# A change to a kernel

A Trainium2 kernel in Tile for eight cores. Each change is traced through the code before it is run; then its result is given, and at the end why.

## The inputs

From the reference program:

~~~python
D_MODEL = 1024
BATCH = 1
SEQ = 1024
DEPTH = 2
N_MIXERS = 2
EXPAND = 2
D_INNER = EXPAND * D_MODEL
A_CHUNK = 128
A_GROUPS = 8
A_GROUP_DIM = D_INNER // A_GROUPS
B_HEADDIM = 64
B_HEADS = D_INNER // B_HEADDIM
B_GROUPS = 8
B_HEADS_PER_GROUP = B_HEADS // B_GROUPS
B_STATE = 128
B_CONV = 4
B_CHUNK = 128
B_GN = B_GROUPS * B_STATE
B_CONV_DIM = D_INNER + 2 * B_GN
B_IN_DIM = D_INNER + B_CONV_DIM + B_HEADS
N_A_LAYERS = (DEPTH + 1) // N_MIXERS
N_B_LAYERS = DEPTH // N_MIXERS
NORM_EPS = 1e-6
LN_EPS = 1e-5
kernel_name = "hybrid_sgu_ssd_interleaved"
_drawn_inputs = setup_float32
def setup_float32(seed: int = 0) -> dict:
    key = jax.random.key(0)
    ks = jax.random.split(key, 20)
    f32 = jnp.float32
    nA, nB = N_A_LAYERS, N_B_LAYERS
    x = jax.random.normal(ks[0], (BATCH, SEQ, D_MODEL), f32)
    norm_w = 1.0 + 0.02 * jax.random.normal(ks[1], (DEPTH, D_MODEL), f32)
    final_norm_w = 1.0 + 0.02 * jax.random.normal(ks[2], (D_MODEL,), f32)
    a_w_in = jax.random.normal(ks[3], (nA, D_MODEL, 3 * D_INNER), f32) * D_MODEL ** -0.5
    a_ln_w = 1.0 + 0.02 * jax.random.normal(ks[4], (nA, D_INNER), f32)
    a_ln_b = 0.02 * jax.random.normal(ks[5], (nA, D_INNER), f32)
    a_w_s = jax.random.normal(ks[6], (nA, A_GROUPS, A_CHUNK, A_CHUNK), f32) * A_CHUNK ** -0.5
    a_b_s = 1.0 + 0.1 * jax.random.normal(ks[7], (nA, A_GROUPS, A_CHUNK), f32)
    a_w_out = jax.random.normal(ks[8], (nA, D_INNER, D_MODEL), f32) * D_INNER ** -0.5
    b_w_in = jax.random.normal(ks[9], (nB, D_MODEL, B_IN_DIM), f32) * D_MODEL ** -0.5
    b_conv_w = jax.random.normal(ks[10], (nB, B_CONV, B_CONV_DIM), f32) * B_CONV ** -0.5
    b_conv_b = 0.02 * jax.random.normal(ks[11], (nB, B_CONV_DIM), f32)
    dt0 = jnp.exp(jax.random.uniform(ks[12], (nB, B_HEADS), f32, np.log(1e-3), np.log(1e-1)))
    b_dt_bias = dt0 + jnp.log(-jnp.expm1(-dt0))
    b_a_log = jnp.log(jax.random.uniform(ks[13], (nB, B_HEADS), f32, 1.0, 16.0))
    b_d_skip = 1.0 + 0.1 * jax.random.normal(ks[14], (nB, B_HEADS), f32)
    b_norm_w = 1.0 + 0.02 * jax.random.normal(ks[15], (nB, D_INNER), f32)
    b_w_out = jax.random.normal(ks[16], (nB, D_INNER, D_MODEL), f32) * D_INNER ** -0.5
    return {"x": x, "norm_w": norm_w, "final_norm_w": final_norm_w,
            "a_w_in": a_w_in, "a_ln_w": a_ln_w, "a_ln_b": a_ln_b, "a_w_s": a_w_s, "a_b_s": a_b_s,
            "a_w_out": a_w_out,
            "b_w_in": b_w_in, "b_conv_w": b_conv_w, "b_conv_b": b_conv_b, "b_dt_bias": b_dt_bias,
            "b_a_log": b_a_log, "b_d_skip": b_d_skip, "b_norm_w": b_norm_w, "b_w_out": b_w_out}
def setup_float32(seed=0):
    import zlib
    import numpy as np
    out = dict(_drawn_inputs(seed))
    spreads = {}
    factors = {'final_norm_w': 2.783,
     'a_ln_w': 7.191,
     'a_ln_b': 6.761,
     'b_conv_b': 3.19,
     'b_norm_w': 4.342}
    for name, (base, spread) in spreads.items():
        noise = np.random.default_rng([zlib.crc32(name.encode()), seed]).standard_normal(out[name].shape)
        drawn = base * np.exp(spread * noise) if base else spread * noise
        out[name] = __import__('jax').numpy.asarray(drawn.astype(out[name].dtype))
    for name, factor in factors.items():
        out[name] = (out[name] * factor).astype(out[name].dtype)
    return out
def setup_inputs():
    return {k: jnp.asarray(v).astype(jnp.bfloat16) for k, v in setup_float32(0).items()}
~~~

## The kernel

This version passes the check below.

~~~python
import concourse.bass as bass
from concourse import mybir
ALL = ("core_a", "core_b", "hbm")
BF = mybir.dt.bfloat16
F32 = mybir.dt.float32
AF = mybir.ActivationFunctionType
OP = mybir.AluOpType
ET = mybir.EngineType
AX = mybir.AxisListType
PIECES = [(0, 256), (256, 256), (512, 256), (768, 256)]
def input_shard_spec():
    return {
        "x": (None, ALL, None),
        "a_w_out": (None, None, ALL),
        "b_w_out": (None, None, ALL),
    }
def kernel(tc, ins, outs):
    nc = tc.nc
    out = outs[0]
    V, S, G, T = nc.vector, nc.scalar, nc.gpsimd, nc.tensor
    import contextlib
    with contextlib.ExitStack() as st:
        pool = st.enter_context(tc.sbuf_pool(name="sb", bufs=1))
        wk = st.enter_context(tc.sbuf_pool(name="wk", bufs=3))
        ps = st.enter_context(tc.psum_pool(name="ps", bufs=1))
        def sb(name, shape, dt=BF):
            return pool.tile(shape, dt, name=name)
        def pmm(w=512):
            t = ps.tile([128, 512], F32, name="mm", tag="mm", bufs=4)
            return t
        xt = sb("xt", [128, 1024])
        nc.sync.dma_start(out=xt[:, 0:512], in_=ins["x"][0][:, 0:512])
        nwr = sb("nwr", [8, 128])
        nc.scalar.dma_start(out=nwr[:], in_=ins["norm_w"][0].rearrange("(k p) -> k p", p=128))
        nc.scalar.dma_start(out=xt[:, 512:1024], in_=ins["x"][0][:, 512:1024])
        S.preload_act_table_set("natural_log_exp_and_others")
        pid = nc.sync.partition_id()
        Q = nc.sync
        wv = sb("wv", [128, 8, 256])
        wzu = sb("wzu", [128, 8, 512])
        wao = sb("wao", [128, 16, 128])
        wz = sb("wz", [128, 8, 260])
        wxb = sb("wxb", [128, 8, 512])
        fwb = sb("fwb", [128, 128])
        wbo = sb("wbo", [128, 16, 128])
        awin = ins["a_w_in"][0].rearrange("(k p) n -> p k n", p=128)
        bwin = ins["b_w_in"][0].rearrange("(k p) n -> p k n", p=128)
        Q.dma_start(out=wv[:], in_=awin[:, :, bass.ds(pid * 256 + 4096, 256)])
        stg = sb("stg", [32, 128])
        rows = {}
        nr = [0]
        def prow(name, ap, n, pat=None):
            rows[name] = nr[0]
            d = stg[nr[0]:nr[0] + n, :]
            Q.dma_start(out=d, in_=ap)
            nr[0] += n
        def two(ap):
            return ap.rearrange("(i p) -> i p", p=128)
        wsr = sb("wsr", [128, 128])
        Q.dma_start(out=wsr[:], in_=ins["a_w_s"][0, bass.ds(pid, 1)].rearrange("o t s -> (o t) s"))
        lnbb = sb("lnbb", [128, 256])
        Q.dma_start(out=lnbb[:], in_=ins["a_ln_b"][:, bass.ds(pid * 256, 256)].to_broadcast([128, 256]))
        bsr = sb("bsr", [1, 128])
        Q.dma_start(out=bsr[:], in_=ins["a_b_s"][0, bass.ds(pid, 1), :])
        prow("lnw", two(ins["a_ln_w"][0, bass.ds(pid * 256, 256)]), 2)
        prow("nw1", two(ins["norm_w"][1, bass.ds(pid * 128, 128)]), 1)
        for tap in range(4):
            prow(f"cwx{tap}", two(ins["b_conv_w"][0, tap, bass.ds(pid * 256, 256)]), 2)
        Q.dma_start(out=wzu[:, :, 0:256], in_=awin[:, :, bass.ds(pid * 256, 256)])
        Q.dma_start(out=wzu[:, :, 256:512], in_=awin[:, :, bass.ds(pid * 256 + 2048, 256)])
        prow("cwB", ins["b_conv_w"][0, :, bass.ds(pid * 128 + 2048, 128)], 4)
        prow("cwC", ins["b_conv_w"][0, :, bass.ds(pid * 128 + 3072, 128)], 4)
        prow("cbx", two(ins["b_conv_b"][0, bass.ds(pid * 256, 256)]), 2)
        prow("cbB", two(ins["b_conv_b"][0, bass.ds(pid * 128 + 2048, 128)]), 1)
        prow("cbC", two(ins["b_conv_b"][0, bass.ds(pid * 128 + 3072, 128)]), 1)
        bnwb = sb("bnwb", [128, 256])
        NR = nr[0]
        hv = sb("hv", [128, 3, 4])
        def loadsA():
            V.memset(wao[0:1, 0, 0:1], 0.0)
            V.memset(wz[0:1, 0, 0:1], 0.0)
            Q.dma_start(out=wao[:], in_=ins["a_w_out"][0].rearrange("(k p) n -> p k n", p=128))
            Q.dma_start(out=wz[:, :, 0:256], in_=bwin[:, :, bass.ds(pid * 256, 256)])
            Q.dma_start(out=wz[:, :, 256:260], in_=bwin[:, :, bass.ds(pid * 4 + 6144, 4)])
            for i, nme in enumerate(("b_dt_bias", "b_a_log", "b_d_skip")):
                Q.dma_start(out=hv[:, i, :], in_=ins[nme][:, bass.ds(pid * 4, 4)].to_broadcast([128, 4]))
        def loadsB(part):
            if part == 0:
                V.memset(wxb[0:1, 0, 256:512], 0.0)
                Q.dma_start(out=wxb[:, :, 256:384], in_=bwin[:, :, bass.ds(pid * 128 + 4096, 128)])
                Q.dma_start(out=wxb[:, :, 384:512], in_=bwin[:, :, bass.ds(pid * 128 + 5120, 128)])
            else:
                V.memset(wxb[0:1, 0, 0:256], 0.0)
                Q.dma_start(out=wxb[:, :, 0:256], in_=bwin[:, :, bass.ds(pid * 256 + 2048, 256)])
        def loadsC():
            V.memset(fwb[0:1, 0:1], 0.0)
            V.memset(wbo[0:1, 0, 0:1], 0.0)
            V.memset(bnwb[0:1, 0:1], 0.0)
            Q.dma_start(out=bnwb[:], in_=ins["b_norm_w"][:, bass.ds(pid * 256, 256)].to_broadcast([128, 256]))
            Q.dma_start(out=fwb[:], in_=ins["final_norm_w"][bass.ds(pid * 128, 128)].unsqueeze(0).to_broadcast([128, 128]))
            Q.dma_start(out=wbo[:], in_=ins["b_w_out"][0].rearrange("(k p) n -> p k n", p=128))
        ident = sb("ident", [128, 128])
        ones = sb("ones", [128, 128])
        um = sb("um", [128, 128])
        t1m = sb("t1m", [128, 128])
        mhalf = sb("mhalf", [128, 16], F32)
        V.memset(ones[:], 1.0)
        V.memset(mhalf[:], -0.5)
        eps6 = sb("eps6", [128, 1], F32)
        V.memset(eps6[:], 1e-6)
        G.affine_select(out=um[:], in_=ones[:], compare_op=OP.is_ge, fill=0.0, base=0, pattern=[[1, 128]], channel_multiplier=-1)
        G.affine_select(out=ident[:], in_=um[:], compare_op=OP.is_ge, fill=0.0, base=0, pattern=[[-1, 128]], channel_multiplier=1)
        G.affine_select(out=t1m[:], in_=ones[:], compare_op=OP.is_gt, fill=0.0, base=0, pattern=[[-1, 128]], channel_multiplier=1)
        def warm(n):
            wrm = pmm()
            for _ in range(n):
                T.matmul(wrm[:].rearrange("p (a b) -> p a b", a=4), ones[:], ones[:].unsqueeze(1).to_broadcast([128, 4, 128]), start=True, stop=True)
        warm(5)
        NP = len(PIECES)
        xnT = [sb(f"xnT{h}", [128, 8, 4, 128]) for h in range(2)]
        x2 = sb("x2", [128, 8, 128])
        rall = sb("rall", [128, 8, 130])
        stg_all = sb("stg_all", [128, 8, 8, 6], F32)
        gA = [sb(f"gA{p}", [128, 8, 2, n]) for p, (t0, n) in enumerate(PIECES)]
        hst = [sb(f"hst{p}", [128, 8, n // 128], F32) for p, (t0, n) in enumerate(PIECES)]
        late = [sb(f"late{p}", [128, 8 * (n // 128) * 130]) for p, (t0, n) in enumerate(PIECES)]
        hnP = [late[p][:, 0:8 * n].rearrange("p (r t) -> p r t", r=8) for p, (t0, n) in enumerate(PIECES)]
        gB = gA
        fin = [late[p][:].rearrange("p (r c d) -> p r c d", r=8, d=130) for p, (t0, n) in enumerate(PIECES)]
        shared = [x2, rall, stg_all, *xnT, *gA, *hst, *late]
        with tc.collective(replica_groups=[list(range(8))], shared_outs=[t[:] for t in shared], sems=len(shared) + 4 * NP) as cc:
            semit = iter(cc.sems)
            def send(dst, src, pat, repeat=True):
                s = next(semit)
                kw = {"repeat": pat} if repeat else {"rearrange": pat}
                inc = cc.remote_dma_broadcast_einops(dst, src, remote_sem=s, **kw)
                cc.wait_inc(s, inc, acquire=[dst])
            def rsqrt(dst, src, n, scale, eps):
                t = wk.tile([128, 16], F32, name="rsq", tag="rsq", bufs=4)
                G.tensor_scalar(out=t[:, 0:n], in0=src, scalar1=scale, scalar2=eps, op0=OP.mult, op1=OP.add)
                G.tensor_tensor(out=dst, in0=t[:, 0:n], in1=mhalf[:, 0:n], op=OP.pow)
            with tc.manual_schedule(engines={ET.PE, ET.DVE, ET.Activation, ET.Pool}):
                program(locals())
def program(L):
    class N:
        pass
    o = N()
    o.__dict__.update(L)
    nc, tc, out, V, S, G, T, wk, ps, sb, pmm, send, rsqrt = (o.nc, o.tc, o.out, o.V, o.S, o.G, o.T, o.wk, o.ps, o.sb, o.pmm, o.send, o.rsqrt)
    xt, wv, wzu, wao, wz, wxb, wbo = o.xt, o.wv, o.wzu, o.wao, o.wz, o.wxb, o.wbo
    ident, ones, um, t1m = o.ident, o.ones, o.um, o.t1m
    xnT, x2, stg_all, gA, hst, hnP, gB, fin, rows = o.xnT, o.x2, o.stg_all, o.gA, o.hst, o.hnP, o.gB, o.fin, o.rows
    NP = len(PIECES)
    def bk(kind, shape, dt):
        w = 1024 if dt == BF else 512
        a = ps.tile([128, w], dt, name="bk" + kind, tag="bk" + kind, bufs=1)
        n = 1
        for d in shape[1:]:
            n *= d
        a = a[0:shape[0], 0:n]
        if len(shape) == 3:
            a = a.rearrange("p (a b) -> p a b", b=shape[2])
        return a
    eps6 = o.eps6
    sq = wk.tile([128, 8, 128], BF, name="ot", tag="ot", bufs=6)[:].rearrange("p a b -> p (a b)")
    ss = sb("ss", [128, 5], F32)
    S.activation(sq[:, 0:512], xt[:, 0:512], AF.Square, scale=1.0 / 32, accum_out=ss[:, 0:1])
    S.activation(sq[:, 512:1024], xt[:, 512:1024], AF.Square, scale=1.0 / 32, accum_out=ss[:, 1:2])
    xnl = [sb(f"xnl{h}", [128, 512]) for h in range(2)]
    tps_ = []
    nw0 = sb("nw0", [128, 8])
    for h in range(2):
        tp = bk(('sm', 'tr')[h], [128, 512], BF)
        for k in range(4):
            T.transpose(tp[:, k * 128:(k + 1) * 128], xt[:, (h * 4 + k) * 128:(h * 4 + k + 1) * 128], ident[:])
        if h == 0:
            tpn = bk('st', [128, 8], BF)
            T.transpose(tpn, o.nwr[:], ident[0:8, 0:8])
            V.tensor_copy(nw0[:], tpn)
        for j in (0, 2):
            xq = xnl[h][:].rearrange("p (k t) -> p k t", k=4)[:, j:j + 2]
            V.tensor_tensor(out=xq, in0=tp.rearrange("p (k t) -> p k t", k=4)[:, j:j + 2], in1=nw0[:, h * 4 + j:h * 4 + j + 2].unsqueeze(2).to_broadcast([128, 2, 128]), op=OP.mult)
            send(xnT[h][:, :, j:j + 2, :], xq, "R p k t -> S p R k t")
    rmsg = sb("rmsg", [128, 130])
    rall = o.rall
    S.activation(ss[:, 2:3], ss[:, 0:1], AF.Identity, bias=eps6[:])
    S.activation(ss[:, 3:4], ss[:, 1:2], AF.Ln, bias=ss[:, 2:3])
    S.activation(ss[:, 4:5], ss[:, 3:4], AF.Exp, scale=-0.5)
    S.activation(rmsg[:, 128:130].bitcast(F32), ss[:, 1:2], AF.Identity, bias=ss[:, 2:3])
    dgx = sb("dgx", [128, 128])
    V.tensor_scalar(out=dgx[:], in0=ident[:], scalar1=ss[:, 4:5], scalar2=None, op0=OP.mult)
    o.warm(5)
    rps = bk('st', [128, 128], F32)
    T.matmul(rps, ones[:], dgx[:], start=True, stop=True)
    V.tensor_copy(rmsg[:, 0:128], rps)
    send(rall[:].bitcast(F32), rmsg[:].bitcast(F32), "R p c -> S p R c")
    NR = o.NR
    wsT = sb("wsT", [128, 128])
    Ct = sb("Ct", [128, 2, 128])
    def aconst():
        tpw = bk('y', [128, 128], BF)
        T.transpose(tpw, o.wsr[:], ident[:])
        V.tensor_tensor(out=wsT[:], in0=tpw, in1=um[:], op=OP.mult)
    def aconst2():
        for i in range(2):
            cps = bk(('sm', 'st')[i], [128, 128], F32)
            T.matmul(cps, o.lnbb[:, i * 128:(i + 1) * 128], wsT[:], start=True, stop=False)
            T.matmul(cps, ones[0:1, :], o.bsr[:], start=False, stop=True)
            S.copy(Ct[:, i, :], cps)
    rws = {}
    def rscale(p):
        t = wk.tile([128, 8, 128], BF, name="ot", tag="ot", bufs=6)
        R = rall[:, 2 * p:2 * p + 2, 0:128]
        G.tensor_tensor(out=t[:, 0:2, :], in0=R, in1=wsT[:].unsqueeze(1).to_broadcast([128, 2, 128]), op=OP.mult)
        for i in range(2):
            G.tensor_tensor(out=t[:, 2 + 2 * i:4 + 2 * i, :], in0=R, in1=Ct[:, i, :].unsqueeze(1).to_broadcast([128, 2, 128]), op=OP.mult)
        rws[p] = t
    vraw = sb("vraw", [128, 8, 256])
    vhat = sb("vhat", [128, 8, 256])
    st_l = sb("st_l", [128, 8, 6], F32)
    def vmm(p, b, ks):
        for c_ in range(2):
            for k in ks:
                T.matmul(p[:, c_ * 256:(c_ + 1) * 256], xnT[k // 4][:, b * 2 + c_, k % 4, :], wv[:, k, :], start=(k == 0 and c_ == 0), stop=(k == 7), skip_group_check=True)
    def vev(p, b):
        for c_ in range(2):
            V.bn_stats(st_l[:, b * 2 + c_, :], p[:, c_ * 256:(c_ + 1) * 256])
        S.copy(vraw[:, 2 * b:2 * b + 2, :], p[:].rearrange("p (c d) -> p c d", c=2))
    o.warm(2)
    pv_ = [pmm() for _ in range(4)]
    for ks in ((0, 1), (2, 3)):
        for b in range(4):
            vmm(pv_[b], b, ks)
        if ks[0] == 0:
            aconst()
    aconst2()
    rscale(0)
    def pv(name, i=0):
        c = rows[name] + i
        return prm[:, c:c + 1]
    dg = sb("dg", [128, 4, 4, 128])
    def mkdg(ct):
        for tap in range(4):
            col = pv(f"cwx{tap}", ct) if ct < 2 else pv("cwB" if ct == 2 else "cwC", tap)
            V.tensor_scalar(out=dg[:, ct, tap, :], in0=ident[:], scalar1=col, scalar2=None, op0=OP.mult)
    prm = sb("prm", [128, NR], F32)
    for b in range(4):
        vmm(pv_[b], b, range(4, 8))
        vev(pv_[b], b)
    send(stg_all[:], st_l[:], "R p c s -> S p R c s")
    send(x2[:], xt[:].rearrange("p (s d) -> p s d", s=8), "R p S d -> S p R d", repeat=False)
    S.preload_act_table(AF.Silu)
    o.loadsA()
    def params():
        tps = bk('tr', [128, NR], BF)
        T.transpose(tps, o.stg[0:NR, :], ident[0:NR, 0:NR])
        V.tensor_copy(prm[:], tps)
    mv = sb("mv", [128, 8, 2], F32)
    rv = sb("rv", [128, 8], F32)
    vq = sb("vq", [128, 8], F32)
    def lnA(a, b):
        for c in range(a, b):
            V.bn_aggr(mv[:, c, :], stg_all[:, :, c, :])
        V.scalar_tensor_tensor(out=vq[:, a:b].unsqueeze(2), in0=rall[:, a:b, 128:130].bitcast(F32), scalar=1e-5, in1=mv[:, a:b, 1:2], op0=OP.mult, op1=OP.add)
        G.tensor_tensor(out=rv[:, a:b], in0=vq[:, a:b], in1=o.mhalf[:, 0:b - a], op=OP.pow)
    def lnV(p):
        for c in (2 * p, 2 * p + 1):
            V.tensor_scalar(out=vhat[:, c, :], in0=vraw[:, c, :], scalar1=mv[:, c, 0:1], scalar2=rv[:, c:c + 1], op0=OP.subtract, op1=OP.mult)
    zus = {}
    def zu(p, mid=None):
        t0, n = PIECES[p]
        c0, ncn = t0 // 128, n // 128
        zs = wk.tile([128, 2, n], BF, name="zsA", tag="zsA", bufs=2)
        us = wk.tile([128, 2, n], BF, name="usA", tag="usA", bufs=2)
        zus[p] = us
        qs = []
        for ct in range(4):
            q = pmm()
            qs.append(q)
            for k in range(8):
                T.matmul(q[:, 0:n].rearrange("p (c t) -> p c t", t=128), wzu[:, k, ct * 128:(ct + 1) * 128], xnT[k // 4][:, c0:c0 + ncn, k % 4, :], start=(k == 0), stop=(k == 7))
            if ct < 2:
                V.tensor_tensor(out=zs[:, ct, :].rearrange("p (c t) -> p c t", t=128), in0=q[:, 0:n].rearrange("p (c t) -> p c t", t=128), in1=rall[:, c0:c0 + ncn, 0:128], op=OP.mult)
                S.activation(zs[:, ct, :], zs[:, ct, :], AF.Silu)
                if ct == 1 and mid:
                    mid()
            else:
                V.tensor_tensor(out=us[:, ct - 2, :], in0=q[:, 0:n], in1=zs[:, ct - 2, :], op=OP.mult)
    def mix(p):
        t0, n = PIECES[p]
        c0, ncn = t0 // 128, n // 128
        us = zus[p]
        gsrc = wk.tile([128, 2, n], BF, name="gsA", tag="gsA", bufs=3)
        for i in range(2):
            q = pmm()
            for c in range(ncn):
                T.matmul(q[:, c * 128:(c + 1) * 128], vhat[:, c0 + c, i * 128:(i + 1) * 128], rws[p][:, c, :], start=True, stop=True)
            m = wk.tile([128, n], BF, name="mA", tag="mA", bufs=2)
            V.scalar_tensor_tensor(out=m[:].rearrange("p (c t) -> p c t", t=128), in0=q[:, 0:n].rearrange("p (c t) -> p c t", t=128), scalar=pv("lnw", i), in1=rws[p][:, 2 + 2 * i:4 + 2 * i, :], op0=OP.mult, op1=OP.add)
            V.tensor_tensor(out=gsrc[:, i, :], in0=m[:], in1=us[:, i, :], op=OP.mult)
        send(gA[p][:], gsrc[:], "R p i t -> S p R i t")
    hb = sb("hb", [128, 1024])
    hsqs, hrs, Rbs = {}, {}, {}
    def aout(p):
        t0, n = PIECES[p]
        c0, ncn = t0 // 128, n // 128
        q = pmm()
        for c in range(ncn):
            T.matmul(q[:, c * 128:(c + 1) * 128], x2[:, c0 + c, :], ident[:], start=(c == 0), stop=False, skip_group_check=True)
        for k in range(16):
            T.matmul(q[:, 0:n], wao[:, k, :], gA[p][:, k // 2, k % 2, :], start=False, stop=(k == 15), skip_group_check=True)
        hw = wk.tile([128, n], BF, name="hw", tag="hw", bufs=2)
        V.tensor_scalar(out=hw[:], in0=q[:, 0:n], scalar1=pv("nw1"), scalar2=None, op0=OP.mult)
        hsq = wk.tile([128, n], BF, name="hsq", tag="hsq", bufs=2)
        S.activation(hsq[:], q[:, 0:n], AF.Square)
        S.copy(hb[:, t0:t0 + n], q[:, 0:n])
        hsqs[p] = hsq
        send(hnP[p], hw[:], "R p t -> S p R t")
    def hsum(p):
        t0, n = PIECES[p]
        ncn = n // 128
        sp = bk('sm', [128, 4], F32)
        for c in range(ncn):
            T.matmul(sp[:, c:c + 1], hsqs[p][:, c * 128:(c + 1) * 128], ones[:, 0:1], start=True, stop=True)
        hl = wk.tile([128, 4], F32, name="hl", tag="hl", bufs=2)
        V.tensor_copy(hl[:, 0:ncn], sp[:, 0:ncn])
        send(hst[p][:], hl[:, 0:ncn], "R p c -> S p R c")
    def hrstd(p):
        t0, n = PIECES[p]
        ncn = n // 128
        hss = wk.tile([128, 4], F32, name="hss", tag="hss", bufs=2)
        V.tensor_reduce(out=hss[:, 0:ncn], in_=hst[p][:].rearrange("p r c -> p c r"), axis=AX.X, op=OP.add)
        hr = wk.tile([128, 4], F32, name="hr", tag="hr", bufs=4)
        rsqrt(hr[:, 0:ncn], hss[:, 0:ncn], ncn, 1.0 / 1024, 1e-6)
        hrs[p] = [hr, None]
    def hdg(p):
        t0, n = PIECES[p]
        hr = hrs[p][0]
        dgr = wk.tile([128, n], BF, name="dgr", tag="dgr", bufs=2)
        for c in range(n // 128):
            V.tensor_scalar(out=dgr[:, c * 128:(c + 1) * 128], in0=ident[:], scalar1=hr[:, c:c + 1], scalar2=None, op0=OP.mult)
        hrs[p][1] = dgr
    def hR(p):
        t0, n = PIECES[p]
        rp = pmm()
        T.matmul(rp[:, 0:n], ones[:], hrs[p][1][:], start=True, stop=True)
        Rb = wk.tile([128, n], F32, name="Rb", tag="Rb", bufs=4)
        S.copy(Rb[:], rp[:, 0:n])
        Rbs[p] = Rb
    def bconst():
        hvf = sb("hvf", [128, 3, 4], F32)
        V.tensor_copy(hvf[:], o.hv[:])
        dsk = sb("dsk", [128, 2], F32)
        for i in range(2):
            G.tensor_copy(dsk[0:64, i:i + 1], hvf[0:64, 2, 2 * i:2 * i + 1])
            G.tensor_copy(dsk[64:128, i:i + 1], hvf[64:128, 2, 2 * i + 1:2 * i + 2])
        dgD = sb("dgD", [128, 2, 128])
        for i in range(2):
            G.tensor_scalar(out=dgD[:, i, :], in0=ident[:], scalar1=dsk[:, i:i + 1], scalar2=None, op0=OP.mult)
        o.hvf, o.dgD = hvf, dgD
    def mid0():
        params()
        lnA(0, 2)
        lnV(0)
    zu(0, mid0)
    lnA(2, 4)
    rscale(1)
    mix(0)
    o.loadsB(0)
    lnV(1)
    mkdg(0)
    zu(1)
    lnA(4, 6)
    rscale(2)
    mix(1)
    o.loadsB(1)
    lnV(2)
    mkdg(1)
    bconst()
    zu(2)
    lnA(6, 8)
    rscale(3)
    mix(2)
    lnV(3)
    mkdg(2)
    mkdg(3)
    aout(0)
    zu(3)
    hsum(0)
    mix(3)
    aout(1)
    hrstd(0)
    hdg(0)
    aout(2)
    hsum(1)
    hR(0)
    hvf, dgD = o.hvf, o.dgD
    pre = sb("pre", [128, 4, 1028])
    V.memset(pre[:, :, 0:3], 0.0)
    prev = sb("prev", [128, 256], F32)
    prevb = sb("prevb", [128, 256])
    prevb7 = sb("prevb7", [128, 256])
    one1 = sb("one1", [128, 1], F32)
    V.memset(one1[:], 1.0)
    nA = sb("nA", [128, 4], F32)
    st = [dict() for _ in range(NP)]
    chs = [dict() for _ in range(8)]
    def zdt(p, c):
        D = st[p]
        if c == 0:
            D["z"] = wk.tile([128, 2, 256], BF, name="zB", tag="zB", bufs=2)
            D["zr"] = wk.tile([128, 2, 256], BF, name="zr", tag="zr", bufs=2)
            D["dtr"] = wk.tile([128, 2, 4], F32, name="dtr", tag="dtr", bufs=2)
        q = pmm()
        for k in range(8):
            T.matmul(q[:, 0:260], hnP[p][:, k, c * 128:(c + 1) * 128], wz[:, k, :], start=(k == 0), stop=(k == 7))
        rc = hrs[p][0][:, c:c + 1]
        V.scalar_tensor_tensor(out=D["dtr"][:, c, :], in0=q[:, 256:260], scalar=rc, in1=hvf[:, 0, :], op0=OP.mult, op1=OP.add)
        S.activation(D["zr"][:, c, :], q[:, 0:256], AF.Copy, scale=rc)
    def dts(p):
        D = st[p]
        m4 = 8
        def w4(name, k=1, dt=F32):
            return wk.tile([128, m4 * k], dt, name=name, tag=name, bufs=2)
        D["w4"] = w4
        D["dflat"] = dflat = D["dtr"][:].rearrange("p c j -> p (c j)")
        if p == 0:
            S.activation(nA[:], hvf[:, 1, :], AF.Exp)
            V.tensor_scalar(out=nA[:], in0=nA[:], scalar1=-1.0, scalar2=None, op0=OP.mult)
        na = w4("na")
        V.scalar_tensor_tensor(out=na[:], in0=dflat, scalar=-1.0, in1=dflat, op0=OP.mult, op1=OP.min)
        e1 = w4("e1")
        S.activation(e1[:], na[:], AF.Exp)
        l1 = w4("l1")
        S.activation(l1[:], e1[:], AF.Ln, bias=1.0)
        D["l1"] = l1
    def dtsB(p):
        D = st[p]
        m4, w4, dflat, l1 = 8, D["w4"], D["dflat"], D["l1"]
        D["dtp"] = dtp = w4("dtp", 2)
        V.scalar_tensor_tensor(out=dtp[:, 0:m4], in0=dflat, scalar=0.0, in1=l1[:], op0=OP.max, op1=OP.add)
        dA = w4("dA")
        V.tensor_tensor(out=dA[:].rearrange("p (c j) -> p c j", j=4), in0=dtp[:, 0:m4].rearrange("p (c j) -> p c j", j=4), in1=nA[:].unsqueeze(1).to_broadcast([128, 2, 4]), op=OP.mult)
        D["dAh"] = dAh = w4("dAh", 1, BF)
        D["dAl"] = dAl = w4("dAl", 1, BF)
        V.tensor_copy(dAh[:], dA[:])
        V.tensor_tensor(out=dAl[:], in0=dA[:], in1=dAh[:], op=OP.subtract)
    def dtsC(p):
        D = st[p]
        dAh = D["dAh"]
        D["sr"] = []
        for c in range(2):
            sr = wk.tile([128, 4, 128], BF, name="sr", tag="sr", bufs=4)
            G.tensor_tensor(out=sr[:], in0=um[:].unsqueeze(1).to_broadcast([128, 4, 128]), in1=dAh[:, c * 4:c * 4 + 4].unsqueeze(2).to_broadcast([128, 4, 128]), op=OP.mult)
            D["sr"].append(sr)
    def dcs(p):
        D = st[p]
        cs = bk("sm", [128, 3, 8], F32)
        for h, dAx in enumerate((D["dAh"], D["dAl"])):
            for i, Lm in enumerate((um, t1m, ones)):
                T.matmul(cs[:, i, :], Lm[:], dAx[:], start=(h == 0 and i == 0), stop=(h == 1), skip_group_check=True)
        ec = wk.tile([128, 3, 8], F32, name="ec", tag="ec", bufs=2)
        S.activation(ec[:], cs, AF.Exp)
        D["ec"] = ec
    def dtp2(p):
        D = st[p]
        V.tensor_tensor(out=D["dtp"][:, 8:16], in0=D["dtp"][:, 0:8], in1=D["ec"][:, 1, :], op=OP.mult)
    def dseg(p, c):
        D = st[p]
        if c == 0:
            D["dec"] = wk.tile([128, 2, 4, 128], BF, name="dec", tag="dec", bufs=2)
        sg = pmm()
        T.matmul(sg[:], t1m[:], D["sr"][c][:].rearrange("p j l -> p (j l)"), start=True, stop=True)
        S.activation(D["dec"][:, c].rearrange("p j l -> p (j l)"), sg[:], AF.Exp)
    def xmm(p, cts):
        t0, n = PIECES[p]
        for ct in cts:
            q = pmm()
            for k in range(8):
                T.matmul(q[:, 0:n], wxb[:, k, ct * 128:(ct + 1) * 128], hnP[p][:, k, :], start=(k == 0), stop=(k == 7))
            V.tensor_tensor(out=pre[:, ct, 3 + t0:3 + t0 + n], in0=q[:, 0:n], in1=Rbs[p][:], op=OP.mult)
    def conv(p, cts):
        t0, n = PIECES[p]
        D = st[p]
        if "xc" not in D:
            D["xc"] = wk.tile([128, 4, n], BF, name="xc", tag="xc", bufs=2)
        xc = D["xc"]
        for ct in cts:
            q2 = pmm()
            for tap in range(4):
                T.matmul(q2[:, 0:n], dg[:, ct, tap, :], pre[:, ct, t0 + tap:t0 + tap + n], start=(tap == 0), stop=(tap == 3))
            cb = pv("cbx", ct) if ct < 2 else pv("cbB" if ct == 2 else "cbC")
            S.activation(xc[:, ct, :], q2[:, 0:n], AF.Silu, bias=cb)
    def pcw(ct, tap):
        return pv("cwB" if ct == 2 else "cwC", tap)
    def convB(p, part):
        t0, n = PIECES[p]
        if part == 0:
            st[p]["cvB"] = acc = wk.tile([128, n], F32, name="cvB", tag="cvB", bufs=1)
            V.tensor_scalar(out=acc[:], in0=pre[:, 2, t0:t0 + n], scalar1=pcw(2, 0), scalar2=None, op0=OP.mult)
        acc = st[p]["cvB"]
        for tap in ((), (1,), (2,), (3,))[part]:
            V.scalar_tensor_tensor(out=acc[:], in0=pre[:, 2, t0 + tap:t0 + tap + n], scalar=pcw(2, tap), in1=acc[:], op0=OP.mult, op1=OP.add)
    def convC(p, a, b):
        t0, n = PIECES[p]
        if a == 0:
            st[p]["cvC"] = wk.tile([128, 2, n], F32, name="cvC", tag="cvC", bufs=2)
        pr = st[p]["cvC"]
        for k in range(a, b):
            if k in (2, 4, 6):
                G.tensor_tensor(out=pr[:, 0], in0=pr[:, 0], in1=pr[:, 1], op=OP.add)
            else:
                tap = (0, 1, 0, 2, 0, 3)[k]
                G.tensor_tensor(out=pr[:, min(k, 1)], in0=pre[:, 3, t0 + tap:t0 + tap + n], in1=pcw(3, tap).to_broadcast([128, n]), op=OP.mult)
    def silB(p):
        D = st[p]
        if "xc" not in D:
            D["xc"] = wk.tile([128, 4, PIECES[p][1]], BF, name="xc", tag="xc", bufs=2)
        S.activation(D["xc"][:, 2, :], D["cvB"][:], AF.Silu, bias=pv("cbB"))
    def silC(p):
        D = st[p]
        if "xc" not in D:
            D["xc"] = wk.tile([128, 4, PIECES[p][1]], BF, name="xc", tag="xc", bufs=2)
        S.activation(D["xc"][:, 3, :], D["cvC"][:, 0], AF.Silu, bias=pv("cbC"))
    def zsilu(p):
        S.activation(st[p]["z"][:], st[p]["zr"][:], AF.Silu)
    def set6():
        S.preload_act_table_set("natural_log_exp_and_others")
    def set18():
        S.preload_act_table(AF.Silu)
    def b4(ap):
        return ap.unsqueeze(2).to_broadcast([128, 4, 64])
    def r4(ap):
        return ap.rearrange("p (j d) -> p j d", j=4)
    def s1t(p):
        D = st[p]
        D["tb"] = tb = bk("y", [128, 2, 128], BF)
        for c in range(2):
            T.transpose(tb[:, c, :], D["xc"][:, 2, c * 128:(c + 1) * 128], ident[:])
    def s1k(p):
        D = st[p]
        D["xtok"] = xtok = wk.tile([128, 2, 128], BF, name="xtok", tag="xtok", bufs=2)
        S.copy(xtok[:], D["tb"])
    def s1c(p):
        D = st[p]
        xc = D["xc"]
        cb = bk("sm", [128, 2, 128], F32)
        for c in range(2):
            T.matmul(cb[:, c, :], xc[:, 2, c * 128:(c + 1) * 128], xc[:, 3, c * 128:(c + 1) * 128], start=True, stop=True)
        cbm = wk.tile([128, 2, 128], BF, name="cbm", tag="cbm", bufs=1)
        V.tensor_tensor(out=cbm[:], in0=cb, in1=um[:].unsqueeze(1).to_broadcast([128, 2, 128]), op=OP.mult)
        D["wT"] = wT = wk.tile([128, 2, 4, 128], BF, name="wT", tag="wT", bufs=2)
        if p < NP - 1:
            V.tensor_tensor(out=wT[:], in0=D["dec"][:], in1=cbm[:].unsqueeze(2).to_broadcast([128, 2, 4, 128]), op=OP.mult)
        else:
            for c, E in ((0, V), (1, G)):
                E.tensor_tensor(out=wT[:, c], in0=D["dec"][:, c], in1=cbm[:, c].unsqueeze(1).to_broadcast([128, 4, 128]), op=OP.mult)
    def s1x(p):
        D = st[p]
        xc = D["xc"]
        tp = bk("st", [128, 2, 256], BF)
        for c in range(2):
            for i in range(2):
                T.transpose(tp[:, c, i * 128:(i + 1) * 128], xc[:, i, c * 128:(c + 1) * 128], ident[:])
        D["xd"] = xd = wk.tile([128, 2, 2, 256], BF, name="xd", tag="xd", bufs=2)
        for c in range(2):
            dp = D["dtp"][:].rearrange("p (a m) -> p a m", a=2)[:, :, c * 4:c * 4 + 4]
            V.tensor_tensor(out=xd[:, c].rearrange("p a (j d) -> p a j d", j=4), in0=r4(tp[:, c, 0:256]).unsqueeze(1).to_broadcast([128, 2, 4, 64]), in1=dp.unsqueeze(3).to_broadcast([128, 2, 4, 64]), op=OP.mult)
        D["g"] = wk.tile([128, 2, 256], BF, name="g", tag="g", bufs=2)
        D["gs"] = wk.tile([128, 4], F32, name="gs", tag="gs", bufs=2)
        D["gn"] = wk.tile([128, 2, 256], BF, name="gn", tag="gn", bufs=2)
    def s0(cg):
        p, c = cg // 2, cg % 2
        if 0 < cg < 7:
            G.tensor_tensor(out=r4(prev[:]), in0=r4(prev[:]), in1=b4(st[p]["ec"][:, 2, c * 4:c * 4 + 4]), op=OP.mult)
    def stmm(p):
        D = st[p]
        D["stp"] = stp = bk("st" if p < NP - 1 else "sm", [128, 2, 256], F32)
        for c in range(2 if p < NP - 1 else 1):
            T.matmul(stp[:, c, :], D["xtok"][:, c, :], D["xd"][:, c, 1, :], start=True, stop=True)
    def ymm(cg):
        p, c = cg // 2, cg % 2
        D = st[p]
        sl = slice(c * 128, (c + 1) * 128)
        xc, xd, wT = D["xc"], D["xd"], D["wT"]
        D["y%d" % c] = y = bk("tr" if c and cg < 7 else "y", [128, 512], F32) if cg < 7 else pmm()
        for j in range(4):
            T.matmul(y[:, j * 64:(j + 1) * 64], wT[:, c, j, :], xd[:, c, 0, j * 64:(j + 1) * 64], start=(j == 0), stop=False, skip_group_check=True)
        for i in range(2):
            T.matmul(y[:, i * 128:(i + 1) * 128], xc[:, i, sl], dgD[:, i, :], start=False, stop=True, skip_group_check=True)
        if cg == 7:
            return
        yoff(cg)
    def yoff(cg):
        p, c = cg // 2, cg % 2
        D = st[p]
        if cg > 0:
            T.matmul(D["y%d" % c][:, 256:512], D["xc"][:, 3, c * 128:(c + 1) * 128], (prevb if cg < 7 else prevb7)[:], start=False, stop=True, skip_group_check=True)
    def prevup(cg):
        p, c = cg // 2, cg % 2
        stp = st[p]["stp"]
        if cg == 6:
            V.tensor_tensor(out=prevb7[:], in0=prev[:], in1=stp[:, c, :], op=OP.add)
            return
        if cg == 0:
            V.tensor_copy(prev[:], stp[:, c, :])
        else:
            V.tensor_tensor(out=prev[:], in0=prev[:], in1=stp[:, c, :], op=OP.add)
        S.copy(prevb[:], prev[:])
    def yev(cg, mid=(None, None)):
        p, c = cg // 2, cg % 2
        D = st[p]
        y, ec = D["y%d" % c], D["ec"]
        g = D["g"][:, c, :]
        if cg > 0:
            yo = wk.tile([128, 256], F32, name="yo", tag="yo", bufs=2)
            V.tensor_tensor(out=r4(yo[:]), in0=r4(y[:, 256:512]), in1=b4(ec[:, 0, c * 4:c * 4 + 4]), op=OP.mult)
            if mid[0]:
                mid[0]()
            yb = wk.tile([128, 256], BF, name="yb", tag="yb", bufs=2)
            V.tensor_tensor(out=yb[:], in0=yo[:], in1=y[:, 0:256], op=OP.add)
            if mid[1]:
                mid[1]()
            V.tensor_tensor(out=g, in0=yb[:], in1=D["z"][:, c, :], op=OP.mult)
        else:
            V.tensor_tensor(out=g, in0=y[:, 0:256], in1=D["z"][:, c, :], op=OP.mult)
    def sqs(cg):
        p, c = cg // 2, cg % 2
        D = st[p]
        gq = wk.tile([128, 256], BF, name="gq", tag="gq", bufs=2)
        g = D["g"][:, c, :]
        if c and cg < 7:
            V.scalar_tensor_tensor(out=gq[:], in0=g, scalar=1.0, in1=g, op0=OP.mult, op1=OP.mult, accum_out=D["gs"][:, c:c + 1])
        else:
            S.activation(gq[:], g, AF.Square, accum_out=D["gs"][:, c:c + 1])
    def lrsqrt(dst, src, n, scale):
        t = wk.tile([128, 16], F32, name="lrs", tag="lrs", bufs=4)
        S.activation(t[:, 0:n], src, AF.Ln, scale=scale, bias=eps6[:])
        S.activation(dst, t[:, 0:n], AF.Exp, scale=-0.5)
    def grs(p, cs):
        D = st[p]
        c0, c1 = cs[0], cs[-1] + 1
        dst, src = D["gs"][:, 2 + c0:2 + c1], D["gs"][:, c0:c1]
        if p < NP - 1:
            rsqrt(dst, src, c1 - c0, 1.0 / 256, 1e-6)
        else:
            lrsqrt(dst, src, c1 - c0, 1.0 / 256)
    def gnorm(cg):
        p, c = cg // 2, cg % 2
        D = st[p]
        if cg == 5:
            gt = wk.tile([128, 256], F32, name="yo", tag="yo", bufs=2)
            G.tensor_tensor(out=gt[:], in0=D["g"][:, c, :], in1=D["gs"][:, 2 + c:3 + c].to_broadcast([128, 256]), op=OP.mult)
            G.tensor_tensor(out=D["gn"][:, c, :], in0=gt[:], in1=o.bnwb[:], op=OP.mult)
            return
        V.scalar_tensor_tensor(out=D["gn"][:, c, :], in0=D["g"][:, c, :], scalar=D["gs"][:, 2 + c:3 + c], in1=o.bnwb[:], op0=OP.mult, op1=OP.mult)
    def s4(p, cs):
        D = st[p]
        m = len(cs)
        c0, c1 = cs[0], cs[-1] + 1
        if c0 == 0:
            D["gsrc"] = wk.tile([128, 2, 256], BF, name="gsB", tag="gsB", bufs=2)
        tg = bk("tr", [128, 2, m * 128], BF)
        for c in cs:
            for i in range(2):
                T.transpose(tg[:, i, (c - c0) * 128:(c - c0 + 1) * 128], D["gn"][:, c, i * 128:(i + 1) * 128], ident[:])
        sl = slice(c0 * 128, c1 * 128)
        if p == NP - 1 and c0 == 0:
            V.tensor_copy(D["gsrc"][:, :, sl], tg)
        else:
            S.copy(D["gsrc"][:, :, sl], tg)
        send(gB[p][:, :, :, sl], D["gsrc"][:, :, sl], "R p i t -> S p R i t")
    def bout(p, c, ks=range(16)):
        t0, n = PIECES[p]
        D = st[p]
        if ks[0] == 0:
            if c == 0:
                D["msg"] = wk.tile([128, 2, 130], BF, name="msg", tag="msg", bufs=2)
            D["bq%d" % c] = q = pmm()
            T.matmul(q[:, 0:128], hb[:, t0 + c * 128:t0 + (c + 1) * 128], ident[:], start=True, stop=False)
        q = D["bq%d" % c]
        for k in ks:
            T.matmul(q[:, 0:128], gB[p][:, k // 2, k % 2, c * 128:(c + 1) * 128], wbo[:, k, :], start=False, stop=(k == 15))
    def bev(p, c, part=2):
        msg, q = st[p]["msg"], st[p]["bq%d" % c]
        if part != 1:
            V.tensor_tensor(out=msg[:, c, 0:128], in0=q[:, 0:128], in1=o.fwb[:], op=OP.mult)
        if part == 0:
            return
        fq = wk.tile([128, 128], BF, name="fq", tag="fq", bufs=2)
        S.activation(fq[:], q[:, 0:128], AF.Square, accum_out=msg[:, c, 128:130].bitcast(F32))
    def bsend(p, cs=(0, 1)):
        c0, c1 = cs[0], cs[-1] + 1
        send(fin[p][:, :, c0:c1, :].bitcast(F32), st[p]["msg"][:, c0:c1, :].bitcast(F32), "R p c d -> S p R c d")
    def finA(p, cs=(0, 1), act=True):
        fss = wk.tile([128, 4], F32, name="fss", tag="fss", bufs=4)
        k = len(cs)
        c0, c1 = cs[0], cs[-1] + 1
        V.tensor_reduce(out=fss[:, 0:k].unsqueeze(2), in_=fin[p][:, :, c0:c1, 128:130].bitcast(F32).rearrange("p r c o -> p c (r o)"), axis=AX.X, op=OP.add)
        fr = wk.tile([128, 4], F32, name="fr", tag="fr", bufs=4)
        for i, c in enumerate(cs):
            st[p]["fr%d" % c] = fr[:, i:i + 1]
        if act:
            lrsqrt(fr[:, 0:k], fss[:, 0:k], k, 1.0 / 1024)
        else:
            rsqrt(fr[:, 0:k], fss[:, 0:k], k, 1.0 / 1024, 1e-6)
    def finB(p, cs=(0, 1)):
        t0, n = PIECES[p]
        for i, c in enumerate(cs):
            ot = wk.tile([128, 8, 128], BF, name="ot", tag="ot", bufs=6)
            V.tensor_scalar(out=ot[:], in0=fin[p][:, :, c, 0:128], scalar1=st[p]["fr%d" % c], scalar2=None, op0=OP.mult)
            nc.sync.dma_start(out=out[0, t0 + c * 128:t0 + (c + 1) * 128, :], in_=ot[:].rearrange("p r d -> p (r d)"))
    set6()
    zdt(0, 0)
    zdt(0, 1)
    dts(0)
    dtsB(0)
    dtsC(0)
    hrstd(1)
    aout(3)
    hsum(2)
    xmm(0, (2, 3))
    dcs(0)
    convC(0, 0, 7)
    convB(0, 0)
    xmm(0, (0,))
    convB(0, 1)
    hsum(3)
    convB(0, 2)
    zdt(1, 0)
    zdt(1, 1)
    dts(1)
    hdg(1)
    dseg(0, 0)
    dseg(0, 1)
    xmm(0, (1,))
    hR(1)
    convB(0, 3)
    dtsB(1)
    set18()
    dtp2(0)
    hrstd(2)
    silB(0)
    silC(0)
    xmm(1, (2,))
    conv(0, (0, 1))
    zsilu(0)
    s1t(0)
    s1k(0)
    s1c(0)
    xmm(1, (3,))
    hdg(2)
    hrstd(3)
    s1x(0)
    set6()
    convC(1, 0, 1)
    dtsC(1)
    zdt(2, 0)
    xmm(1, (0,))
    for p in (1, 2):
        a = 2 * (p - 1)
        q = p - 1
        convC(p, 1, 2)
        convB(p, 0)
        stmm(q)
        ymm(a)
        prevup(a)
        s0(a + 1)
        if p == 1:
            o.loadsC()
            hdg(3)
            hR(2)
        convC(p, 2, 6)
        dcs(p)
        yev(a)
        sqs(a)
        convB(p, 1)
        zdt(p + 1, 1)
        dts(p + 1)
        ymm(a + 1)
        prevup(a + 1)
        yev(a + 1)
        dseg(p, 0)
        dseg(p, 1)
        set18()
        xmm(p, (1,))
        sqs(a + 1)
        grs(q, (0, 1))
        convC(p, 6, 7)
        if p == 2:
            bout(0, 0)
            bev(0, 0, 1)
            bout(0, 1)
            bev(0, 1, 1)
        convB(p, 2)
        dtsB(p + 1)
        if p == 2:
            bev(0, 0, 0)
        convB(p, 3)
        if p == 2:
            bev(0, 1, 0)
        dtp2(p)
        s0(2 * p)
        if p == 2:
            bsend(0)
        dtsC(p + 1)
        if p == 1:
            xmm(2, (2,))
        gnorm(a)
        gnorm(a + 1)
        conv(p, (0, 1))
        silB(p)
        silC(p)
        zsilu(p)
        xmm(p + 1, ((3,), (2,))[p - 1])
        s1x(p)
        s4(q, (0, 1))
        if p == 1:
            zdt(3, 0)
        else:
            xmm(3, (3,))
        s1t(p)
        s1k(p)
        if p == 2:
            finA(0, act=False)
        s1c(p)
        if p == 1:
            convC(2, 0, 1)
            hR(3)
        set6()
        xmm(p + 1, (0,))
    dseg(3, 0)
    dseg(3, 1)
    finB(0, (0,))
    stmm(2)
    ymm(4)
    prevup(4)
    s0(5)
    yev(4)
    finB(0, (1,))
    dcs(3)
    set18()
    sqs(4)
    grs(2, (0,))
    xmm(3, (1,))
    ymm(5)
    prevup(5)
    s0(6)
    yev(5)
    dtp2(3)
    sqs(5)
    gnorm(4)
    grs(2, (1,))
    gnorm(5)
    conv(3, (2, 3, 0, 1))
    s1t(3)
    s1k(3)
    s1c(3)
    bout(1, 0)
    s1x(3)
    s4(2, (0,))
    zsilu(3)
    bev(1, 0, 1)
    bout(1, 1)
    bev(1, 1, 1)
    s4(2, (1,))
    stmm(3)
    ymm(6)
    set6()
    ymm(7)
    prevup(6)
    yoff(7)
    yev(6, (lambda: bev(1, 0, 0), lambda: bev(1, 1, 0)))
    sqs(6)
    grs(3, (0,))
    bsend(1)
    yev(7)
    o.warm(3)
    sqs(7)
    gnorm(6)
    s4(3, (0,))
    bout(2, 0)
    grs(3, (1,))
    gnorm(7)
    s4(3, (1,))
    bev(2, 0)
    bout(2, 1)
    bev(2, 1)
    bsend(2)
    finA(1)
    o.warm(1)
    bout(3, 0)
    bev(3, 0)
    bsend(3, (0,))
    finB(1, (0,))
    bout(3, 1)
    bev(3, 1)
    bsend(3, (1,))
    finB(1, (1,))
    finA(2)
    finB(2)
    finA(3, (0,))
    finB(3, (0,))
    finA(3, (1,))
    finB(3, (1,))
~~~

## The check

Each version is built for the chip and then run in the instruction-level simulator with its race detector on. The run must end, and the outputs must be finite and agree with the reference within bounds. A version can fail by a data race, a semaphore race, a deadlock, NaN or inf, wrong values, a read of memory that it has not written, or a refusal by the build. The simulator fills memory that was never written with NaN and refuses most reads of bytes that still belong to an earlier tile. Tile gives a tile its slot at its first write; tiles of one tag take their slots in the order in which the code first writes them, while other ready work may be reordered; a deadlock over slots is found when the kernel is built.

## Change 1, to the kernel above

~~~diff
--- before.py
+++ after.py
@@ -73,7 +73,7 @@
         prow("cbx", two(ins["b_conv_b"][0, bass.ds(pid * 256, 256)]), 2)
         prow("cbB", two(ins["b_conv_b"][0, bass.ds(pid * 128 + 2048, 128)]), 1)
         prow("cbC", two(ins["b_conv_b"][0, bass.ds(pid * 128 + 3072, 128)]), 1)
-        bnwb = sb("bnwb", [128, 256])
+        bnr = sb("bnr", [16, 128])
         NR = nr[0]
         hv = sb("hv", [128, 3, 4])
         def loadsA():
@@ -95,8 +95,8 @@
         def loadsC():
             V.memset(fwb[0:1, 0:1], 0.0)
             V.memset(wbo[0:1, 0, 0:1], 0.0)
-            V.memset(bnwb[0:1, 0:1], 0.0)
-            Q.dma_start(out=bnwb[:], in_=ins["b_norm_w"][:, bass.ds(pid * 256, 256)].to_broadcast([128, 256]))
+            V.memset(bnr[0:1, 0:1], 0.0)
+            Q.dma_start(out=bnr[:], in_=two(ins["b_norm_w"][0]))
             Q.dma_start(out=fwb[:], in_=ins["final_norm_w"][bass.ds(pid * 128, 128)].unsqueeze(0).to_broadcast([128, 128]))
             Q.dma_start(out=wbo[:], in_=ins["b_w_out"][0].rearrange("(k p) n -> p k n", p=128))
         ident = sb("ident", [128, 128])
@@ -368,30 +368,29 @@
     mix(0)
     o.loadsB(0)
     lnV(1)
-    mkdg(0)
     zu(1)
     lnA(4, 6)
     rscale(2)
     mix(1)
     o.loadsB(1)
     lnV(2)
-    mkdg(1)
     bconst()
     zu(2)
     lnA(6, 8)
     rscale(3)
     mix(2)
     lnV(3)
-    mkdg(2)
-    mkdg(3)
+    mkdg(0)
     aout(0)
     zu(3)
     hsum(0)
     mix(3)
     aout(1)
+    mkdg(1)
     hrstd(0)
     hdg(0)
     aout(2)
+    mkdg(2)
     hsum(1)
     hR(0)
     hvf, dgD = o.hvf, o.dgD
@@ -568,7 +567,7 @@
             V.tensor_tensor(out=xd[:, c].rearrange("p a (j d) -> p a j d", j=4), in0=r4(tp[:, c, 0:256]).unsqueeze(1).to_broadcast([128, 2, 4, 64]), in1=dp.unsqueeze(3).to_broadcast([128, 2, 4, 64]), op=OP.mult)
         D["g"] = wk.tile([128, 2, 256], BF, name="g", tag="g", bufs=2)
         D["gs"] = wk.tile([128, 4], F32, name="gs", tag="gs", bufs=2)
-        D["gn"] = wk.tile([128, 2, 256], BF, name="gn", tag="gn", bufs=2)
+        D["gn"] = wk.tile([128, 2, 128], BF, name="gn", tag="gn", bufs=2)
     def s0(cg):
         p, c = cg // 2, cg % 2
         if 0 < cg < 7:
@@ -645,25 +644,29 @@
             rsqrt(dst, src, c1 - c0, 1.0 / 256, 1e-6)
         else:
             lrsqrt(dst, src, c1 - c0, 1.0 / 256)
+    bnT = sb("bnT", [128, 16])
+    def bnw(part):
+        if part == 0:
+            t = bk("st", [128, 16], BF)
+            T.transpose(t, o.bnr[:], ident[0:16, 0:16])
+            V.tensor_copy(bnT[:], t)
+            return
+        k = slice(4 * part - 4, 4 * part)
+        G.tensor_tensor(out=wbo[:, k, :], in0=wbo[:, k, :], in1=bnT[:, k].unsqueeze(2).to_broadcast([128, 4, 128]), op=OP.mult)
     def gnorm(cg):
         p, c = cg // 2, cg % 2
         D = st[p]
-        if cg == 5:
-            gt = wk.tile([128, 256], F32, name="yo", tag="yo", bufs=2)
-            G.tensor_tensor(out=gt[:], in0=D["g"][:, c, :], in1=D["gs"][:, 2 + c:3 + c].to_broadcast([128, 256]), op=OP.mult)
-            G.tensor_tensor(out=D["gn"][:, c, :], in0=gt[:], in1=o.bnwb[:], op=OP.mult)
-            return
-        V.scalar_tensor_tensor(out=D["gn"][:, c, :], in0=D["g"][:, c, :], scalar=D["gs"][:, 2 + c:3 + c], in1=o.bnwb[:], op0=OP.mult, op1=OP.mult)
+        V.tensor_scalar(out=D["gn"][:, c, :], in0=ident[:], scalar1=D["gs"][:, 2 + c:3 + c], scalar2=None, op0=OP.mult)
     def s4(p, cs):
         D = st[p]
         m = len(cs)
         c0, c1 = cs[0], cs[-1] + 1
         if c0 == 0:
             D["gsrc"] = wk.tile([128, 2, 256], BF, name="gsB", tag="gsB", bufs=2)
-        tg = bk("tr", [128, 2, m * 128], BF)
+        tg = bk("tr", [128, 2, m * 128], F32)
         for c in cs:
             for i in range(2):
-                T.transpose(tg[:, i, (c - c0) * 128:(c - c0 + 1) * 128], D["gn"][:, c, i * 128:(i + 1) * 128], ident[:])
+                T.matmul(tg[:, i, (c - c0) * 128:(c - c0 + 1) * 128], D["g"][:, c, i * 128:(i + 1) * 128], D["gn"][:, c, :], start=True, stop=True)
         sl = slice(c0 * 128, c1 * 128)
         if p == NP - 1 and c0 == 0:
             V.tensor_copy(D["gsrc"][:, :, sl], tg)
@@ -713,6 +716,7 @@
     set6()
     zdt(0, 0)
     zdt(0, 1)
+    mkdg(3)
     dts(0)
     dtsB(0)
     dtsC(0)
@@ -735,6 +739,7 @@
     dseg(0, 1)
     xmm(0, (1,))
     hR(1)
+    o.loadsC()
     convB(0, 3)
     dtsB(1)
     set18()
@@ -762,12 +767,13 @@
         q = p - 1
         convC(p, 1, 2)
         convB(p, 0)
+        if p == 1:
+            bnw(0)
         stmm(q)
         ymm(a)
         prevup(a)
         s0(a + 1)
         if p == 1:
-            o.loadsC()
             hdg(3)
             hR(2)
         convC(p, 2, 6)
@@ -787,6 +793,9 @@
         sqs(a + 1)
         grs(q, (0, 1))
         convC(p, 6, 7)
+        if p == 1:
+            bnw(1)
+            bnw(2)
         if p == 2:
             bout(0, 0)
             bev(0, 0, 1)
@@ -804,6 +813,9 @@
         if p == 2:
             bsend(0)
         dtsC(p + 1)
+        if p == 1:
+            bnw(3)
+            bnw(4)
         if p == 1:
             xmm(2, (2,))
         gnorm(a)
~~~

### Trace

1. Hunks in order.
- `bnwb` [128,256] becomes `bnr` [16,128], bf16, pool `sb`.
- `loadsC` memsets and loads `bnr` from all of `b_norm_w[0]`.
- `mkdg(0..3)` move later (`dg`, DVE).
- Tag "gn" shrinks to [128,2,128].
- New `bnT` [128,16] and `bnw(part)`: part 0 uses tag "bkst", PE and DVE; parts 1..4 use Pool on `wbo`.
- `gnorm` now writes a diagonal on DVE; its Pool branch with tag "yo" goes.
- `s4` makes an F32 tile in "bktr" and replaces transposes by matmuls on `D["g"]` and `D["gn"]`.
- `o.loadsC()` moves to just after `hR(1)`.
- `bnw(0)` sits before `stmm(0)`, `bnw(1)`, `bnw(2)` after `convC(1,6,7)`, `bnw(3)`, `bnw(4)` after `dtsC(2)`.

2. `bnr` load. `two(ins["b_norm_w"][0])` turns 2048 values into "(i p) -> i p" with p=128, so 16 rows of 128. The destination is [16,128]; shapes agree. `b_norm_w` is absent from `input_shard_spec`, so every core holds all 2048 values, and the old `pid * 256` slice confirms a full vector. `two` and `bnr` are in `kernel`'s scope, and `program(locals())` carries `bnr` into `o`. The memset of `bnr[0:1, 0:1]` is followed by a DMA over the whole tile, a WAW that Tile orders. Every byte the transpose reads is covered by the DMA.

3. Does anything use `bnwb` still? Its two readers were the two branches of `gnorm`, both replaced, and the load in `loadsC`, replaced. No stale name remains.

4. `mkdg`. `dg[:, ct]` is read only in `conv`. First readers: `conv(0, (0, 1))` for ct 0 and 1, `conv(3, (2, 3, 0, 1))` for ct 2 and 3. `mkdg(0)` runs before `aout(0)`, `mkdg(1)` before `hrstd(0)`, `mkdg(2)` before `hsum(1)`, `mkdg(3)` after `zdt(0, 1)`. All precede `conv(0, ...)`. Their `prm` operand is written by `params()` inside `mid0`, during `zu(0)`. So all sixteen diagonals exist in time. The placement inserts DVE work only, with inputs already produced earlier in the text.

5. `bnw(0)` on PSUM. `bk("st", [128, 16], BF)` takes a [128,1024] bf16 tile, 2048 bytes, one bank, and views 16 columns. The transpose takes [16,128] to [128,16] with `ident[0:16, 0:16]`; the shapes match. The Trainium skill's PSUM page warns that a 2-byte transpose writes in pairs of slots: 16 is even, step 1 and start at the bank base, so each element lands at its own address.

6. Can slot "bkst" (bufs=1) form a cycle? Previous user: `s1x(0)`, whose `tp` is read by the DVE writes of `xd`. Next user: `stmm(0)`. Text order is `s1x(0)`, ..., `bnw(0)`, `stmm(0)`. The PE transpose waits for the two `xd` reads; DVE then copies to `bnT`; `stmm(0)` on PE waits for that copy. The DVE work ahead of the copy includes `convB(1, 0)`, whose `pre[:, 2]` came from `xmm(0, (2, 3))` and `xmm(1, (2,))`, earlier on PE. The transpose also waits for the `bnr` DMA, which for its data waits on the DVE memset of `bnr` after `hR(1)`. Every wait points to an earlier line. No cycle.

7. `bnw(1..4)`. k slices: part 1 gives 0:4, part 2 gives 4:8, part 3 gives 8:12, part 4 gives 12:16; each chunk is scaled once, since all stand under `p == 1`. Operands: `wbo[:, k, :]` [128,4,128], `bnT[:, k].unsqueeze(2)` broadcast to [128,4,128], all SBUF bf16, so Pool touches no PSUM. Output equals in0 exactly, element on element. The GPSIMD page warns that one Q7 core may run ahead, but each partition of `bnT` and `wbo` is read by the core that owns it, and `bnT` comes from DVE, a dependency Tile synchronises.

8. Is `wbo` read before it is scaled? First reader is `bout(0, 0)` under `p == 2`. The scaling is in trip p=1, so a RAW from Pool to PE holds. The load itself is ahead: `loadsC` runs before the loop, and Pool's first product waits for that DMA. Pool stalling there delays `dtsC(2)` and `s0(2)`, but for its data the DMA needs only the DVE memset, so the stall likely ends.

9. Is the folding right? `bout` pairs `gB[p][:, k // 2, k % 2, ...]` with `wbo[:, k, :]`. Rank r=k//2 and half i=k%2 stand for channel 256r+128i+p = 128k+p. `wbo[p, k]` is row 128k+p of `b_w_out`, and `bnT[p, k]` = `bnr[k, p]` = `b_norm_w[128k+p]`. At k=0, 7 and 15 the offsets are 0, 896 and 1920 on both. The weight sits after the norm's per-token scale, so it commutes with it. Indices agree.

10. `gnorm` and `s4`. `gn[t, t'] = ident * rs[t]`, so `gn` is diagonal. The matmul gives out[d, t'] = sum over t of g[t, d] * gn[t, t'] = g[t', d] * rs[t'], the same layout as the former transpose of the normalised `g`. `ident` is [128,128], matching `D["gn"][:, c, :]`; scalar1 is an F32 [128,1] slice of `gs`. The product of zero entries with `g` yields NaN only if `g` is not finite, and `g` already fed the square sum.

11. Bank of `tg`: m=2 gives 2*256 = 512 F32, exactly the tile's width and 2 KiB; m=1 gives 256. Four matmuls with `start=True` in one bank: could a later clear hurt an earlier one? The PSUM page says the clear touches bits, not data; each group is a single complete matmul in disjoint columns, so nothing is lost. For c0=1 the column is `(c - c0) * 128` = 0, inside the tile. The evacuating `S.copy` or `V.tensor_copy` has the same [128,2,m*128] shape as `D["gsrc"][:, :, sl]`.

12. Lifetime of `D["g"]`: it now lives until `s4`. Tag "g" has bufs=2, so p=2 reuses p=0's slot at `yev(4)`; `s4(0, (0, 1))` ended in trip p=1. p=3 reuses p=1's at `yev(6)`; `s4(1, (0, 1))` stands in trip p=2. Tag "gn" follows the same pattern: first write by p=2 is `gnorm(4)`, after `s4(0)`; by p=3 `gnorm(6)`, after `s4(1)`. No wait on a later line.

13. `gs` order: `grs(q, (0, 1))` precedes `gnorm(a)`; `grs(2, (1,))` precedes `gnorm(5)`; `grs(3, (0,))` precedes `gnorm(6)`. Every scale is written before its diagonal. Dropping the Pool branch frees one use of "yo" and strands no wait.

14. Cross-core reuse. `fin[p]` overlays `hnP[p]`, and `gB` is `gA`. A core's `bsend(0)` needs every peer's `s4(0)` message; on each peer the new matmuls stand after `xmm(0, ...)` and `zdt(0, ...)` on PE, in its manual order. `s4(0)` still depends, through `g`, on the `hnP` pieces that follow `aout(0)`'s reads of `gA[0]`. The number of `send` calls is unchanged, so `cc.sems` still suffices.

15. Precision. rs rounds to bf16 in the diagonal, and `wbo` times weight rounds to bf16 once; formerly `gn` rounded to bf16 per element, as `gsrc` does now. Each is at most about 2^-9 relative, on one layer's branch added to the residual `hb`. `dgx` and `hdg` already put an rsqrt into bf16. The bounds are not printed, so a small risk stays. SBUF shrinks: `bnwb` goes, "gn" halves, `bnr` and `bnT` are small.

16. Weighing: no fault found. Riskiest access is Pool's in-place scaling of `wbo`, closed by its place under `p == 1` against `bout(0, 0)` under `p == 2`, with the index match of step 9. The remaining doubt is rounding. The forecast is that the check passes.

Verdict before the run: it passes the check (chance of passing: 90 in 100).

### Result

The version passed the check.

## Why change 1 passed

A near version deadlocked:

~~~text
concourse.bass_interp.DeadlockException: Deadlock detected!
Tile bkst_1116 (needed by I-1117, InstMatmult from kernel.py::651) is waiting for a slot of tag 'bkst' (without tag= or offset=, a tile's tag is its name) of pool 'ps' (bufs=1); all of that tag's slots are held by bkst_1096.
If the tiles on a line above must be live at the same time, raise bufs= for their tag or give some of them another tag.
Core 0, ins I-1118, InstTensorCopy from kernel.py::652 deadlocked waiting for instruction I-1117, InstMatmult from kernel.py::651 to complete in instruction I-1118
[cut]
~~~

From that version to this one:

~~~diff
--- before.py
+++ after.py
@@ -768,4 +768,6 @@
         convC(p, 1, 2)
         convB(p, 0)
+        if p == 1:
+            bnw(0)
         stmm(q)
         ymm(a)
@@ -775,6 +777,4 @@
             hdg(3)
             hR(2)
-        if p == 1:
-            bnw(0)
         convC(p, 2, 6)
         dcs(p)
~~~

The place that could most easily break is tag "bkst", which has one slot (`bufs=1`). `bnw(0)` takes it for a PE transpose, and `V.tensor_copy(bnT[:], t)` empties it. In this version the call stands before `stmm(q)`. The previous holder is the `tp` of `s1x(0)`, whose two `xd` reads already stand earlier in DVE's order, so every wait points backwards.

In the near version `bnw(0)` stood after `hR(2)`, once `stmm(0)` had taken the slot for `stp`. That tile is read by `prevup(0)` and again by `prevup(1)`, because `stp[:, c, :]` serves both chunks. `prevup(1)` is issued later in the loop body. The transpose I-1117 waited for the slot held by bkst_1096 (by the code, that `stp`). I-1118, the copy, waited for I-1117, and `prevup(1)` sat behind I-1118 in DVE's order, which `tc.manual_schedule` fixes to the written order. The cycle closes there.

The deciding rule comes from the code and the message: under the engines' fixed order, a one-slot tile's last read must not wait for the next tile's first write or for anything behind it. Moving `bnw(0)` above `stmm(q)` is the whole cure. The near version's deadlock gave no finished simulated run, and neither version's behaviour on a chip was run.

The trace in hindsight. The forecast was right. Step 6 decided it: it follows slot "bkst" from `s1x(0)` through `bnw(0)` to `stmm(0)` and finds no forward wait, which is where the near version broke. Its final step named the `wbo` scaling as the riskiest access instead. Step 15 is false where it says each rounding is "at most about 2^-9 relative": bf16 has 8 significant bits, so rounding to nearest can err by up to 2^-8. Step 15 also rested on bounds that are not printed; the result settles that the rounding stays within them for these inputs.

To carry over. When a change adds a short-lived tile to a one-slot PSUM tag under a manual schedule, list every read of the tile holding the slot, the later chunk's included, and check that the last one is issued before the new tile's own evacuation on that engine and that it waits for nothing behind the new tile's first write.
